# A change to a kernel

A Trainium2 kernel in raw Bass. Each change is traced through the code before it is run; then its result is given, and at the end why.

## The inputs

From the reference program:

~~~python
D_MODEL = 1024
BATCH = 1
SEQ = 512
DEPTH = 2
CTX_LEN = 256
GRID_W = 64
N_BRANCH = 4
BRANCH_W = D_MODEL // N_BRANCH
MLA_HEADS = 4
MLA_NOPE = 64
MLA_ROPE = 32
MLA_V = 64
MLA_Q_LORA = 256
MLA_KV_LORA = 128
ML_HEADS = 4
ML_DH = 64
ML_CONV = 3
ML_CHUNK = 64
GLA_HEADS = 4
GLA_DK = 32
GLA_DV = 64
GLA_RANK = 16
GLA_TAU = 16.0
GLA_CHUNK = 64
DIFF_HEADS = 4
DIFF_DQK = 32
DIFF_DV = 64
ROPE_DIM = 32
ROPE_BASE = 10000.0
Q_BLOCK = 128
N_EXPERTS = 16
EC_CAPACITY = 2
EXPERT_FF = 1408
NEG_BIG = -1e30
EPS = 1e-6
MLA_COLS = (MLA_Q_LORA, MLA_KV_LORA, MLA_ROPE)
ML_COLS = (2 * ML_HEADS * ML_DH, ML_HEADS * ML_DH, ML_HEADS * ML_DH, 2 * ML_HEADS, 2 * ML_HEADS)
GLA_COLS = (GLA_HEADS * GLA_DK, GLA_HEADS * GLA_DK, GLA_HEADS * GLA_DV, GLA_HEADS * GLA_DV, 2 * GLA_RANK)
DIFF_COLS = (DIFF_HEADS * 2 * DIFF_DQK, DIFF_HEADS * 2 * DIFF_DQK, DIFF_HEADS * DIFF_DV)
MIXER_COLS = (sum(MLA_COLS), sum(ML_COLS), sum(GLA_COLS), sum(DIFF_COLS))
N_IN = sum(MIXER_COLS)
~~~

The reference program's inputs, by name, type and shape:

~~~text
x: float32 [1, 512, 1024]
c: float32 [1, 1024]
ctx: float32 [1, 256, 1024]
c_ctx: float32 [1024]
w_ada: float32 [2, 1024, 6144]
b_ada: float32 [2, 6144]
g_mix_pre: float32 [2, 1024]
g_mix_post: float32 [2, 1024]
g_ffn_pre: float32 [2, 1024]
g_ffn_post: float32 [2, 1024]
w_in: float32 [2, 1024, 3024]
g_q_lat: float32 [2, 256]
w_uq: float32 [2, 256, 384]
g_kv_lat: float32 [2, 128]
w_ukv: float32 [2, 128, 512]
w_conv: float32 [2, 3, 512]
b_conv: float32 [2, 512]
b_igate: float32 [2, 2, 4]
b_fgate: float32 [2, 2, 4]
g_mlstm_out: float32 [2, 256]
w_alpha2: float32 [2, 2, 16, 128]
b_alpha: float32 [2, 2, 128]
g_gla_out: float32 [2, 256]
diff_lambda: float32 [2, 4, 32]
g_diff_out: float32 [2, 256]
w_branch: float32 [2, 4, 256, 1024]
w_gate: float32 [2, 1024, 4096]
b_gate: float32 [2, 4096]
w_out: float32 [2, 1024, 1024]
w_router: float32 [2, 1024, 16]
w_e_gate: float32 [2, 16, 1024, 1408]
w_e_up: float32 [2, 16, 1024, 1408]
w_e_down: float32 [2, 16, 1408, 1024]
~~~

## The kernel

This version passes the check below. Parts that the changes do not touch are left out, as marked.

~~~python
import math
from contextlib import ExitStack
import numpy as np
import concourse.bass as bass
from concourse import mybir
F32 = mybir.dt.float32
ALU = mybir.AluOpType
AF = mybir.ActivationFunctionType
AX = mybir.AxisListType
P = 128
D = 1024
KD = D // P
CTX, LAT = 256, 512
T = CTX + LAT
NT = T // P
CT = CTX // P
DEPTH = 2
NE = 16
FF = 1408
NF = FF // P
CAP_L, CAP_C = 2 * LAT // NE, 2 * CTX // NE
CAPS = CAP_L + CAP_C
EPS = 1e-6
NEG_BIG = -1e30
SLOTS = 3
SLOT = KD * 512
PIECES_ADA = 12
PIECES_EXP = 9
PIECES_IN, PIECES_MERGE = 7, 8 + 2
NEXT_ADA = lambda L: PIECES_ADA if L + 1 < DEPTH else 0
N_IN = [PIECES_ADA]
for _L in range(DEPTH):
    N_IN.append(N_IN[_L] + PIECES_IN + NEXT_ADA(_L) + PIECES_MERGE + PIECES_EXP * NE)
N_ADA = [0] + [N_IN[_L] + PIECES_IN for _L in range(DEPTH - 1)]
N_MERGE = [N_IN[_L] + PIECES_IN + NEXT_ADA(_L) for _L in range(DEPTH)]
N_EXP = [N_MERGE[_L] + PIECES_MERGE for _L in range(DEPTH)]
W_IN_SPLIT = (456, 512, 512, 304, 512, 512, 256)
_PACK = [("g_mix_pre", 8), ("g_ffn_pre", 8), ("g_mix_post", 8), ("g_ffn_post", 8), ("b_ada", 48),
# ... lines 39 to 41 left out
PK = {}
# ... lines 43 to 46 left out
PACK_W = _at
_CONST = [("ident", 128), ("ones", 128), ("m_fwd", 128), ("m_bwd", 128), ("heads", 4), ("cos", 64), ("sin", 64),
          ("iota", 64), ("tokens", NT), ("resets", 768), ("rows", 1024), ("eps", 1)]
CO = {}
# ... lines 51 to 54 left out
CONST_W = _at
def constants():
    c = np.zeros((P, CONST_W), np.float32)
    def put(name, a):
        s, w = CO[name]
        c[:a.shape[0], s:s + w] = a
# ... lines 61 to 76 left out
    rows = np.zeros((8, 8, P), np.float32)
    rows[np.arange(8), np.arange(8)] = 1
# ... lines 79 to 81 left out
class Order:
    def __init__(self, eng, sems, own):
        self.eng, self.sems, self.own = eng, sems, own
        self.n, self.k, self.per, self.e = {}, {}, {}, None
    def value(self, name, add):
        if self.e is None:
            self.n[name] = self.n.get(name, 0) + add
            return self.n[name]
        self.k[name] = self.k.get(name, 0) + add
        return self.e * self.per[name] + (self.n.get(name, 0) + self.k[name])
    def seq(self, ins):
        ins.then_inc(self.sems[self.own], 1)
        self.eng.wait_ge(self.sems[self.own], self.value(self.own, 1))
    def nth(self, name, by=1):
        return self.value(name, by)
    def begin(self, e, per):
        self.e, self.per, self.k = e, per, {}
    def finish_loop(self, iterations):
        assert self.k == self.per, (self.own, self.k, self.per)
        for name, k in self.per.items():
            self.n[name] = self.n.get(name, 0) + iterations * k
def hybrid_layers(nc, I, out, stop=None):
    ctx = ExitStack()
    with ctx:
        def sb(name, cols):
            return ctx.enter_context(nc.sbuf_tensor(name, [P, cols], F32))
        X = sb("X", NT * D)[:, :].rearrange("p (t d) -> p t d", t=NT)
        HT = sb("HT", KD * T)[:, :].rearrange("p (k t) -> p k t", k=KD)
# ... lines 110 to 114 left out
        WORK_W = 16896
        work = sb("work", WORK_W)
        YT = YTr.rearrange("p (b i t) -> p b i t", b=4, i=2)
        idx = ctx.enter_context(nc.sbuf_tensor("idx", [P, 2], mybir.dt.uint32))
        first_row = [CTX if L == DEPTH - 1 else 0 for L in range(DEPTH)]
        xn_rows = [nc.dram_tensor(f"xn_rows{L}", (T - first_row[L], D), F32, kind="Internal").ap() for L in range(DEPTH)]
        f_rows = [nc.dram_tensor(f"f_rows{L}", (T - first_row[L], D), F32, kind="Internal").ap() for L in range(DEPTH)]
        banks = [ctx.enter_context(nc.psum_tensor(f"bank{i}", [P, 512], F32)) for i in range(8)]
        def cc(name):
            s, w = CO[name]
            return const[:, s:s + w]
        def pk(name):
            s, w = PK[name]
            return packs[:, s:s + w]
        ident, ones = cc("ident"), cc("ones")
# ... lines 130 to 137 left out
        sems = {n: ctx.enter_context(nc.semaphore(n)) for n in names}
        def ada_pieces(L):
            return [(512, KD, I["w_ada"][L, :, 512 * p:512 * (p + 1)].rearrange("(k p) n -> p k n", p=P)) for p in range(PIECES_ADA)]
        def in_pieces(L):
            out_, s = [], 0
            for w in W_IN_SPLIT:
                out_.append((w, KD, I["w_in"][L, :, s:s + w].rearrange("(k p) n -> p k n", p=P)))
                s += w
            return out_
        def merge_pieces(L):
            out_ = []
            for half in range(2):
                for n in range(4):
                    c0 = n * D + half * 512
                    out_.append((512, KD, I["w_gate"][L, :, c0:c0 + 512].rearrange("(k p) n -> p k n", p=P)))
            for half in range(2):
                out_.append((512, KD, I["w_out"][L, :, 512 * half:512 * half + 512].rearrange("(k p) n -> p k n", p=P)))
            return out_
        EXP_W = (512, 512, 512, 512, 384, 384)
        EXP_DOWN = (4, 4, 3)
        def slot(n, w=512, k=KD):
            s = (n % SLOTS) * SLOT
            return ring[:, s:s + k * w].rearrange("p (k n) -> p k n", k=k)
        w_in = [sems[f"w_in{i}"] for i in range(SLOTS)]
        def landings(n):
            return 16 * (n // SLOTS + 1)
        marks = {}
        rings = {"a": [(0, (0, 1, 2))], "d": [(0, (3, 4, 5))]}
        def ring_bank(kind, n):
            start, of = [r for r in rings[kind] if r[0] <= n][-1]
            return banks[of[(n - start) % len(of)]]
        def segs(L, queries=False):
            return [(CTX, LAT)] if (L == DEPTH - 1 and queries) else [(CTX, LAT), (0, CTX)]
        def qtiles(L):
            return list(range(CT if L == DEPTH - 1 else 0, NT))
        def area(start, cols):
            assert start + cols <= WORK_W, (start, cols)
            return work[:, start:start + cols]
        def views(spec):
            at, d = 0, {}
            for n, w in spec:
                d[n] = area(at, w)
                at += w
            return d
        V_N = views([("xn", NT * D), ("junk", D)])
# ... lines 183 to 198 left out
        RAW = 4 * 772
# ... lines 200 to 260 left out
        e_xs = area(o, KD * CAPS).rearrange("p (k j) -> p k j", k=KD)
        o += KD * CAPS
        e_hid = area(o, FF)
        o += FF
        e_hidT = area(o, NF * CAPS).rearrange("p (f j) -> p f j", f=NF)
        o += NF * CAPS
        e_sg = area(o, 2 * 512).rearrange("p (b n) -> p b n", b=2)
# ... lines 268 to 294 left out
        s_sel = small[:, 504:506]
        def parts(n, cap):
            if cap != 64:
                return [(cap, 0, n)]
            return [(P, 0, n - 256)] + ([(64, n - 256, 256)] if n < 512 else [])
        block = ctx.enter_context(nc.Block())
        piece_done = {}
        PER_E = {"dve": {}, "act": {}, "pe": {}}
        @block.tensor
        def _(pe):
            c = Order(pe, sems, None)
            st = {"a": 0, "d": 0, "pv": 0}
            def job(kind):
                n = st[kind]
                start, of = rings[kind][-1]
                if n - start >= len(of):
                    pe.wait_ge(sems[kind + "_free"], n - len(of) + 1)
                st[kind] = n + 1
                return ring_bank(kind, n)
            def ring_a(of):
                pe.wait_ge(sems["a_free"], st["a"])
                rings["a"].append((st["a"], of))
            def used(n, kind="a"):
                piece_done[n] = (kind + "_done", st[kind])
            def fm(w, c0, M, off, n):
                b = job("a")
                for k in range(KD):
                    ins = pe.matmul(b[0:M, 0:n], w[:, k, c0:c0 + M], HT[:, k, off:off + n], start=(k == 0), stop=(k == KD - 1))
                ins.then_inc(sems["a_done"], 1)
            def tm(w, c0, n, t):
                b = job("a")
                for k in range(KD):
                    ins = pe.matmul(b[:, 0:n], HT[:, k, t * P:(t + 1) * P], w[:, k, c0:c0 + n], start=(k == 0), stop=(k == KD - 1))
                ins.then_inc(sems["a_done"], 1)
            def transpose_tiles(kind, src, tiles, rows=P):
                b = job(kind)
                for i, t in enumerate(tiles):
                    ins = pe.transpose(b[0:rows, i * P:(i + 1) * P], src(t), ident)
                ins.then_inc(sems[kind + "_done"], 1)
            def seg_tiles(off, n):
                return range(off // P, (off + n) // P)
            def norm_transposes(L, xn):
                pe.wait_ge(sems["xn"], c.nth("xn", 1))
                for k in range(KD):
                    for off, n in SEG:
                        transpose_tiles("a", lambda t: xn[:, t, k * P:(k + 1) * P], seg_tiles(off, n))
                pe.wait_ge(sems["a_free"], st["a"])
# ... lines 342 to 357 left out
            def finish_transposes(y):
                pe.wait_ge(sems["y_ready"], c.nth("y_ready"))
                for i in range(2):
                    for off, n in QS:
                        transpose_tiles("d", lambda t: y[:, t, i * P:(i + 1) * P], seg_tiles(off, n))
# ... lines 363 to 407 left out
                def scores(it):
                    for m in range(maps):
                        for off, n in key_pieces(it[1]):
                            b = job("a")
                            pe.matmul(b[:, 0:n], q(it, m), k(it, m, off, n), start=True, stop=True).then_inc(sems["a_done"], 1)
                        marks[("S", L, maps, it, m)] = st["a"]
                def turn(i, it):
                    pe.wait_ge(sems["att_p"], c.nth("att_p"))
                    if maps == 2:
                        pe.wait_ge(sems["att_a"], c.nth("att_a"))
                    keys = range(sum(n for _, n in key_pieces(it[1])) // P)
                    for first in range(0, len(keys), 4):
                        transpose_tiles("d", lambda t: p(it, i % 2)[:, t * P:(t + 1) * P], keys[first:first + 4])
                    marks[("T", L, maps, it)] = st["d"]
                def weigh(it):
                    pe.wait_ge(sems["d_free"], st["d"])
                    b = job("d")
                    keys = range(sum(n for _, n in key_pieces(it[1])) // P)
                    for t in keys:
                        ins = pe.matmul(b[:, 0:64], PT[:, t * P:(t + 1) * P], v[:, t, it[0], :],
                                        start=(t == 0), stop=(t == len(keys) - 1))
                    ins.then_inc(sems["d_done"], 1)
# ... lines 430 to 464 left out
                def products(h, j):
                    hp = (h % 2) * 64
                    for off, n in (QS if j < CT else QS[:1]):
                        b = job("d")
                        pe.matmul(b[:, 0:n], m_qk[hp:hp + 64, 2 + h // 2, j * P:(j + 1) * P],
                                       m_qk[hp:hp + 64, h // 2, off:off + n], start=True, stop=True).then_inc(sems["d_done"], 1)
# ... lines 471 to 531 left out
                    def scores(t):
                        b = job("d")
                        pe.matmul(b[:, :].rearrange("p (h c) -> p h c", h=4), g_ki[:, t * P:(t + 1) * P],
                                       g_qm[:, :, t * P:(t + 1) * P], start=True, stop=True).then_inc(sems["d_done"], 1)
# ... lines 536 to 566 left out
                def q(it, m):
                    g = it[0] * 2 + m
                    return d_q[(g % 4) * 32:(g % 4) * 32 + 32, g // 4, it[1] * P:(it[1] + 1) * P]
                def k(it, m, off, n):
                    g = it[0] * 2 + m
                    return d_k[(g % 4) * 32:(g % 4) * 32 + 32, g // 4, off:off + n]
                attention(L, [(h, t) for h in range(4) for t in QT], 2, q, k, lambda it, b: d_P[:, b, 0, :], d_PT, d_v)
                finish_transposes(d_y)
            def merge(L):
                pe.wait_ge(sems["d_free"], st["d"])
                n0 = N_MERGE[L]
                pe.wait_ge(sems["pack_in"], 16 * (2 * L + 2))
                for half in range(2):
                    for n_ in range(4):
                        n = n0 + half * 4 + n_
                        pe.wait_ge(w_in[(n) % SLOTS], landings(n))
                        w = slot(n)
                        for d4 in range(4):
                            dt = half * 4 + d4
                            for off, ln in QS:
                                fm(w, d4 * P, P, off, ln)
# ... lines 588 to 593 left out
                pe.wait_ge(sems["mg_sum"], c.nth("mg_sum"))
                for half in range(2):
                    n = n0 + 8 + half
                    pe.wait_ge(w_in[(n) % SLOTS], landings(n))
                    w = slot(n)
# ... lines 599 to 604 left out
            def gate_rows(diag):
                for _ in QS:
                    pe.wait_ge(sems["diag"], c.nth("diag"))
                    for half in range(2):
                        b = job("a")
                        for k in range(4):
                            ins = pe.matmul(b[:, k * P:(k + 1) * P], ones, diag[:, half * 4 + k, :], start=True, stop=True)
                        ins.then_inc(sems["a_done"], 1)
            def moe(L):
# ... lines 614 to 621 left out
                for off, n in QS:
                    b = job("d")
                    for i, t in enumerate(seg_tiles(off, n)):
                        ins = pe.transpose(b[0:NE, i * P:(i + 1) * P], e_aff[:, t, :], ident)
                    ins.then_inc(sems["d_done"], 1)
                pe.wait_ge(sems["pos"], c.nth("pos"))
                b = job("d")
                for t in QT:
                    ins = pe.transpose(b[:, t * NE:(t + 1) * NE], e_mk[0:NE, t * P:(t + 1) * P], ident[0:NE, 0:NE])
                ins.then_inc(sems["d_done"], 1)
                pe.wait_ge(sems["a_free"], st["a"])
                pe.wait_ge(sems["d_free"], st["d"])
                cap = CAPS if len(QS) == 2 else CAP_L
                two = cap == 64
                n0 = N_EXP[L]
                def choose():
                    pe.wait_ge(sems["sel"], c.nth("sel"))
                    for t in QT:
                        ins = pe.matmul(banks[5][0:cap, 0:2], e_sel[:, t, 0:cap], e_ta[:, t, :], start=(t == QT[0]), stop=(t == QT[-1]))
                    if two:
                        for t in QT:
                            ins = pe.matmul(banks[5][64:64 + cap, 0:2], e_sel[:, t, 0:cap], e_ta[:, t, :],
                                            start=(t == QT[0]), stop=(t == QT[-1]))
                    ins.then_inc(sems["chosen"], 1)
                def turn_rows():
                    pe.wait_ge(sems["rows_in"], c.nth("rows_in", 16))
                    pe.nop(nofuse=True)
                    for k in range(KD):
                        ins = pe.transpose(banks[2 + k // 4][:, (k % 4) * cap:(k % 4 + 1) * cap], e_rows[0:cap, k * P:(k + 1) * P],
                                           ident[0:cap, 0:cap])
                    ins.then_inc(sems["rows_t"], 1)
                def expert(e, last):
                    def wpiece(i):
                        n = n0 + i
                        pe.wait_ge(sems[f"w_in{n % SLOTS}"], (e * 3 + (n // SLOTS + 1)) * 16)
                    def gate_up(g):
                        for u in range(2):
                            wpiece(2 * g + u)
                            n = EXP_W[2 * g + u]
                            w = slot(n0 + 2 * g + u, n)
                            for k in range(KD if two else 0):
                                b = banks[(0, 2, 0)[g] + u]
                                pe.matmul(b[0:64, 0:256], e_xs[:, k, 0:64], w[:, k, 0:256], start=(k == 0), stop=(k == KD - 1))
                                ins = pe.matmul(b[64:128, 0:n - 256], e_xs[:, k, 0:64], w[:, k, 256:n],
                                                start=(k == 0), stop=(k == KD - 1))
                            for k in range(0 if two else KD):
                                ins = pe.matmul(banks[(0, 2, 0)[g] + u][0:cap, 0:n], e_xs[:, k, 0:cap], w[:, k, :],
                                                start=(k == 0), stop=(k == KD - 1))
                            ins.then_inc(sems["gu"], 1)
                    def turn_hidden(g):
                        pe.wait_ge(sems["hid"], c.nth("hid"))
                        pe.nop(nofuse=True)
                        b = banks[(4, 5, 4)[g]]
                        for j in range(2 if two else 0):
                            rows = P if 4 * g + 2 + j < NF else 64
                            ins = pe.transpose(b[:, j * P:j * P + rows], e_hid[0:rows, 512 * g + j * P:512 * g + (j + 1) * P],
                                               ident[0:rows, 0:rows])
                        for i, f in enumerate(range(4 * g, min(4 * g + 4, NF)) if not two else ()):
                            ins = pe.transpose(banks[(4, 5, 4)[g]][:, i * cap:(i + 1) * cap], e_hid[0:cap, f * P:(f + 1) * P],
                                               ident[0:cap, 0:cap])
                        ins.then_inc(sems["hid_t"], 1)
                    def down(i):
                        pe.wait_ge(sems["hid_f"], c.nth("hid_f"))
                        wpiece(6 + i)
                        kk = EXP_DOWN[i]
                        w = slot(n0 + 6 + i, 1024, kk)
                        for k in range(kk):
                            f = 4 * i + k
                            at = 4 * i + ((0, 2, 1, 3)[k] if two else k)
                            for half in range(2):
                                lo = 64 * half if two else 0
                                ins = pe.matmul(banks[6 + half][lo:lo + cap, :], e_hidT[:, at, 0:cap], w[:, k, half * 512:half * 512 + 512],
                                                start=(f == 0), stop=(f == NF - 1))
                        ins.then_inc(sems["ys"], 1)
                    pe.wait_ge(sems["xs"], c.nth("xs"))
                    gate_up(0)
                    if not last:
                        choose()
                    gate_up(1)
                    turn_hidden(0)
                    gate_up(2)
                    if not last:
                        pe.wait_ge(sems["idx_next"], c.nth("idx_next"))
                    turn_hidden(1)
                    if not last:
                        turn_rows()
                    pe.wait_ge(sems["ys_a"], c.nth("ys_a"))
                    pe.wait_ge(sems["ys_d"], c.nth("ys_d"))
                    down(0)
                    turn_hidden(2)
                    down(1)
                    down(2)
                choose()
                turn_rows()
                pe.wait_ge(sems["idx_next"], c.nth("idx_next"))
                per = {"xs": 1, "sel": 1, "idx_next": 1, "rows_in": 16, "ys_a": 1, "ys_d": 1, "hid": 3, "hid_f": 3}
                with pe.Fori(0, NE - 1) as e:
                    c.begin(e, per)
                    expert(e, False)
                    c.e = None
                c.finish_loop(NE - 1)
                expert(NE - 1, True)
                pe.wait_ge(sems["ys_a"], c.nth("ys_a"))
                pe.wait_ge(sems["ys_d"], c.nth("ys_d"))
            pe.wait_ge(sems["const_in"], 16)
            for L in range(DEPTH):
                SEG, QS, QT = segs(L), segs(L, True), qtiles(L)
                pe.wait_ge(sems["pack_in"], 16 * (2 * L + 1))
                if L == 0:
                    pe.wait_ge(sems["silc"], c.nth("silc"))
                    for p in range(PIECES_ADA + 1):
                        ada(L, p)
                norm_transposes(L, V_N["xn"].rearrange("p (t d) -> p t d", t=NT))
                mla(L)
                mlstm(L)
                gla(L)
                diff(L)
                merge(L)
                gate_rows(o_diag)
                QALL, SEG = SEG, QS
# ... lines 742 to 746 left out
        def _(act):
            c = Order(act, sems, "act_order")
            st = {"a": 0}
            def do(*a, **kw):
                c.seq(act.activation(*a, **kw))
            def copy(dst, src):
                c.seq(act.activation(dst, src, AF.Copy))
            def bank():
                return ring_bank("a", c.n["a_done"] - 1)
# ... lines 756 to 769 left out
            def norm_stats(L, junk, tiles, first):
                if not first:
                    act.wait_ge(sems["layer_done"], c.nth("layer_done"))
                for t in tiles:
                    do(junk, X[:, t, :], AF.Square, accum_out=s_ssq[:, t:t + 1])
                act.sem_inc(sems["ssq"], 1)
                root("ms", s_rt, s_ms, "rt")
            def root(need, dst, src, ready):
                act.wait_ge(sems[need], c.nth(need))
                do(dst, src, AF.Sqrt)
                act.sem_inc(sems[ready], 1)
            def norm_mod(L, s):
                for k in range(KD):
                    for off, n in SEG:
                        act.wait_ge(sems["a_done"], c.nth("a_done"))
                        b = bank()
                        j = 0 if off else 1
                        do(HT[:, k, off:off + n], b[:, 0:n], AF.Identity, scale=s_A[:, s, j, k:k + 1], bias=s_B[:, s, j, k:k + 1])
                        act.sem_inc(sems["a_free"], 1)
            def softplus_parts(dst, src, need, ready):
                act.wait_ge(sems[need], c.nth(need))
                do(dst, src, AF.Abs)
                do(dst, dst, AF.Exp, scale=-1.0)
                do(dst, dst, AF.Ln, bias=ones[0:dst.shape[0], 0:1])
                act.sem_inc(sems[ready], 1)
# ... lines 795 to 875 left out
            def finish():
                root("hs_ms", s_hs[:, 2, :], s_hs[:, 1, :], "hs_rt")
                act.wait_ge(sems["branch_done"], c.nth("branch_done"))
            def mlstm(L):
# ... lines 880 to 904 left out
                for h in range(4):
# ... lines 906 to 914 left out
                    for j in range(NT):
# ... lines 916 to 918 left out
                        for d in range(2):
                            ts = ml_tiles(L, d, j)
                            for lat, (lo, hi) in enumerate(((0, CT), (CT, NT))):
                                r = [t for t in ts if lo <= t < hi]
                                if r:
                                    a, z = r[0] * P, (r[-1] + 1) * P
                                    do(m_W[:, j % 2, d, a:z], mb[(d, lat)][:, a - lo * P:z - lo * P], AF.Exp, scale=-1.0,
                                       bias=m_gE[:, (d * NT + j) * 8 + 4 * d + h:(d * NT + j) * 8 + 4 * d + h + 1])
                        act.sem_inc(sems["ml_w"], 1)
# ... lines 928 to 930 left out
            def gla(L):
# ... lines 932 to 947 left out
                for t in range(NT):
# ... lines 949 to 951 left out
                    if t in QT:
                        do(YT[:, 2, t // 3, (t % 3) * 256:(t % 3) * 256 + 256], b[:, 256:512], AF.Silu)
                    act.sem_inc(sems["a_free"], 1)
                for d in range(2):
# ... lines 956 to 1002 left out
            def merge(L):
                i = 0
                for half in range(2):
                    for n_ in range(4):
                        for d4 in range(4):
                            for off, ln in QS:
# ... lines 1009 to 1012 left out
                                do(g_gb[:, i % 2, 0:ln], b[:, 0:ln], AF.Sigmoid,
                                   bias=pk("b_gate")[:, n_ * 8 + half * 4 + d4:n_ * 8 + half * 4 + d4 + 1])
                                act.sem_inc(sems["a_free"], 1)
                                act.sem_inc(sems["gate"], 1)
                                i += 1
                act.wait_ge(sems["mg_prod"], c.nth("mg_prod", 2))
                for half in range(2):
                    for t in QT:
                        act.wait_ge(sems["a_done"], c.nth("a_done"))
                        b = bank()
                        do(o_junk[:, 0:512], b[:, :], AF.Square, accum_out=s_ssq2[:, half, t:t + 1])
                        copy(o_y[:, t, half * 512:half * 512 + 512], b[:, :])
                        act.sem_inc(sems["a_free"], 1)
                act.sem_inc(sems["yo"], 1)
                root("ms", s_rt, s_ms, "rt")
                rows(o_row)
            def rows(row):
                for i in range(len(QS)):
                    if i:
                        act.wait_ge(sems["row_free"], c.nth("row_free"))
                    for half in range(2):
                        act.wait_ge(sems["a_done"], c.nth("a_done"))
                        b = bank()
                        copy(row[:, half * 512:half * 512 + 512], b[:, :])
                        act.sem_inc(sems["a_free"], 1)
                    act.sem_inc(sems["grow"], 1)
            def moe(L):
                act.wait_ge(sems["rt_max"], c.nth("rt_max"))
                do(e_aff[:, QT[0]:NT, :], e_aff[:, QT[0]:NT, :], AF.Exp)
                act.sem_inc(sems["rt_exp"], 1)
                cap = CAPS if len(QS) == 2 else CAP_L
                def hidden(g):
                    act.wait_ge(sems["gu"], c.nth("gu"))
                    n = EXP_W[2 * g]
                    for rows, c0, c1 in parts(n, cap):
                        do(e_sg[0:rows, g % 2, c0:c1], banks[(0, 2, 0)[g]][0:rows, c0:c1], AF.Silu)
                    act.sem_inc(sems["silu"], 1)
                    c.nth("gu")
                def turned(g):
                    act.wait_ge(sems["hid_t"], c.nth("hid_t"))
                    n = min(4, NF - 4 * g)
                    copy(e_hidT[:, 4 * g:4 * g + n, 0:cap], banks[(4, 5, 4)[g]][:, 0:n * cap].rearrange("p (f j) -> p f j", f=n))
                    act.sem_inc(sems["hid_f"], 1)
                def expert():
                    hidden(0)
                    hidden(1)
                    turned(0)
                    hidden(2)
                    turned(1)
                    turned(2)
                    act.wait_ge(sems["idx_now"], c.nth("idx_now"))
                    act.wait_ge(sems["ys"], c.nth("ys", 3))
                    do(e_ys[0:cap, 0:512], banks[6][0:cap, :], AF.Copy, scale=s_sel[0:cap, 1:2])
                    act.sem_inc(sems["ys_a"], 1)
                act.sem_inc(sems["ys_a"], 1)
                per = {"gu": 6, "hid_t": 3, "idx_now": 1, "ys": 3, "act_order": 7 + (cap == 64)}
                with act.Fori(0, NE) as e:
                    c.begin(e, per)
                    expert()
                    c.e = None
                c.finish_loop(NE)
                for t in QT:
                    if t == QT[0]:
                        act.wait_ge(sems["f_back"], c.nth("f_back", 16))
                    do(e_junk, facc[:, t, :], AF.Square, accum_out=s_ssq[:, t:t + 1])
                act.sem_inc(sems["ssq"], 1)
                root("ms", s_rt, s_ms, "rt")
                rows(e_row)
            act.wait_ge(sems["const_in"], 16)
            act.wait_ge(sems["x_in"], 48)
            for L in range(DEPTH):
                SEG, QS, QT = segs(L), segs(L, True), qtiles(L)
                act.wait_ge(sems["pack_in"], 16 * (2 * L + 1))
                if L == 0:
                    do(s_sc, s_cs, AF.Silu)
                    act.sem_inc(sems["silc"], 1)
                    for p in range(PIECES_ADA + 1):
# ... lines 1090 to 1097 left out
                SEG = QS
# ... lines 1099 to 1102 left out
        def _(dve):
            c = Order(dve, sems, "dve_order")
            st = {"d": 0}
            S = c.seq
            def bank():
                return ring_bank("d", c.n["d_done"] - 1)
            def tt(o_, a, b, op):
                S(dve.tensor_tensor(o_, a, b, op))
            def ts(o_, a, s1, op0, s2=None, op1=None):
                if op1 is None:
                    S(dve.tensor_scalar(o_, a, s1, None, op0))
                else:
                    S(dve.tensor_scalar(o_, a, s1, s2, op0, op1))
            def copy(o_, a):
                S(dve.tensor_copy(o_, a))
            def stt(o_, a, s, b, op0, op1):
                S(dve.scalar_tensor_tensor(out=o_, in0=a, scalar=s, in1=b, op0=op0, op1=op1))
            def scan(o_, a, b, init, op0, op1):
                S(dve.tensor_tensor_scan(o_, a, b, init, op0, op1))
            def norm_apply(xn, tiles, src):
                dve.wait_ge(sems["ssq"], c.nth("ssq"))
                t0 = tiles[0]
                ts(s_ms[:, t0:NT], s_ssq[:, t0:NT], 1.0 / D, ALU.mult, EPS, ALU.add)
                dve.sem_inc(sems["ms"], 1)
                dve.wait_ge(sems["rt"], c.nth("rt"))
                S(dve.reciprocal(s_r[:, t0:NT], s_rt[:, t0:NT]))
                if xn is not None:
                    for t in tiles:
                        ts(xn[:, t, :], src[:, t, :], s_r[:, t:t + 1], ALU.mult)
                    dve.sem_inc(sems["xn"], 1)
            def modulation(L):
                dve.wait_ge(sems["mod"], c.nth("mod"))
                b_ada = pk("b_ada").unsqueeze(2).to_broadcast([P, 48, 2])
                tt(s_mod, s_mod, b_ada, ALU.add)
                for s in range(2):
                    pre = pk(("g_mix_pre", "g_ffn_pre")[s])
                    post = pk(("g_mix_post", "g_ffn_post")[s])
                    for j in range(2):
                        stt(s_A[:, s, j, :], s_mod[:, 24 * s + 8:24 * s + 16, j], 1.0, pre, ALU.add, ALU.mult)
                        tt(s_G[:, s, j, :], s_mod[:, 24 * s + 16:24 * s + 24, j], post, ALU.mult)
                        copy(s_B[:, s, j, :], s_mod[:, 24 * s:24 * s + 8, j])
            def rope(x, t, groups, tmp):
                def tab(name):
                    v = cc(name)[:, (t - CT) * 16:(t - CT + 1) * 16].rearrange("p (a f) -> p a f", a=2)
                    return v.unsqueeze(1).to_broadcast([P, groups, 2, 8]) if groups > 1 else v
# ... lines 1148 to 1163 left out
            def attention(L, items, maps, p, PT, y, scale):
                def maxima(i, it):
                    ks = key_pieces(it[1])
                    for m in range(maps):
                        end = marks[("S", L, maps, it, m)]
                        dve.wait_ge(sems["a_done"], end)
                        for x, (off, n) in enumerate(ks):
                            b = ring_bank("a", end - len(ks) + x)
                            S(dve.tensor_reduce(s_mx[:, i % 2, m, x:x + 1], b[:, 0:n], AX.X, ALU.max))
                        if len(ks) == 2:
                            tt(s_mx[:, i % 2, m, 0:1], s_mx[:, i % 2, m, 0:1], s_mx[:, i % 2, m, 1:2], ALU.max)
                        ts(s_nb[:, i % 2, m:m + 1], s_mx[:, i % 2, m, 0:1], -scale, ALU.mult)
                        dve.sem_inc(sems["att_max"], 1)
                def sums(i, it, m):
                    r = s_rs[:, i % 2, m:m + 1]
                    if len(key_pieces(it[1])) == 2:
                        tt(r, s_sum[:, i % 2, m, 0:1], s_sum[:, i % 2, m, 1:2], ALU.add)
                    else:
                        copy(r, s_sum[:, i % 2, m, 0:1])
                    S(dve.reciprocal(r, r))
                def combine(i, it):
                    n = sum(n for _, n in key_pieces(it[1]))
                    dve.wait_ge(sems["att_p"], c.nth("att_p"))
                    for m in range(maps):
                        sums(i, it, m)
                    if maps == 2:
                        tt(s_rs[:, i % 2, 1:2], s_rs[:, i % 2, 1:2], s_lam[:, 4:5], ALU.mult)
                        ts(p(i % 2, 1)[:, 0:n], p(i % 2, 1)[:, 0:n], s_rs[:, i % 2, 1:2], ALU.mult)
                        stt(p(i % 2, 0)[:, 0:n], p(i % 2, 0)[:, 0:n], s_rs[:, i % 2, 0:1], p(i % 2, 1)[:, 0:n],
                            ALU.mult, ALU.subtract)
                        dve.sem_inc(sems["att_a"], 1)
                def turned(it):
                    n = sum(n for _, n in key_pieces(it[1]))
                    for at in range(0, n, 512):
                        ln = min(512, n - at)
                        dve.wait_ge(sems["d_done"], c.nth("d_done"))
                        b = bank()
                        copy(PT[:, at:at + ln], b[:, 0:ln])
                        dve.sem_inc(sems["d_free"], 1)
                def result(i, it):
                    dve.wait_ge(sems["d_done"], c.nth("d_done"))
                    b = bank()
                    o_ = y[:, it[1], it[0] * 64:it[0] * 64 + 64]
                    if maps == 1:
                        ts(o_, b[:, 0:64], s_rs[:, i % 2, 0:1], ALU.mult)
                    else:
                        copy(o_, b[:, 0:64])
                    dve.sem_inc(sems["d_free"], 1)
# ... lines 1212 to 1234 left out
            def finish(br, y, gain, factor=1.0):
                dve.sem_inc(sems["y_ready"], 1)
                for i in range(2):
                    for off, n in QS:
                        dve.wait_ge(sems["d_done"], c.nth("d_done"))
                        b = bank()
                        if gain is None:
                            copy(YT[:, br, i, off:off + n], b[:, 0:n])
                        else:
                            ts(YT[:, br, i, off:off + n], b[:, 0:n], gain[:, i:i + 1], ALU.mult, factor, ALU.mult)
                        dve.sem_inc(sems["d_free"], 1)
                dve.sem_inc(sems["branch_done"], 1)
# ... lines 1247 to 1294 left out
                    def runs(src):
                        if d == 0:
                            return [src[:, 0:T]]
                        return [src[:, CTX - 1::-1], src[:, T - 1:CTX - 1:-1]]
                    def last():
                        return 0
# ... lines 1301 to 1352 left out
            def gated(y, br):
                for t in QT:
                    tt(y[:, t, :], y[:, t, :], YT[:, br, t // 3, (t % 3) * 256:(t % 3) * 256 + 256], ALU.mult)
# ... lines 1356 to 1433 left out
            def merge(L):
                i = 0
                for half in range(2):
                    for n_ in range(4):
                        for d4 in range(4):
                            dt = half * 4 + d4
                            for off, ln in QS:
                                dve.wait_ge(sems["d_done"], c.nth("d_done"))
# ... lines 1442 to 1463 left out
            def residual(s, y, row, diag):
                for i, (off, n) in enumerate(QS):
                    j = 0 if off else 1
                    for k in range(KD):
                        ts(diag[:, k, :], ident, s_G[:, s, j, k:k + 1], ALU.mult)
                    dve.sem_inc(sems["diag"], 1)
                    dve.wait_ge(sems["grow"], c.nth("grow"))
# ... lines 1471 to 1520 left out
            def moe(L):
# ... lines 1522 to 1529 left out
                def select(e):
                    copy(s_pc[:, 0, t0:NT], e_pos[:, t0:NT, bass.ds(e, 1)].squeeze(2))
                    copy(e_ta[:, t0:NT, 1], e_aff[:, t0:NT, bass.ds(e, 1)].squeeze(2))
                    for off, n in QS:
                        a, b = off // P, (off + n) // P
                        w0, cp = (0, CAP_L) if off else (CAP_L, CAP_C)
                        tt(e_sel[:, a:b, w0:w0 + cp], cc("iota")[:, 0:cp].unsqueeze(1).to_broadcast([P, b - a, cp]),
                           s_pc[:, 0, a:b].unsqueeze(2).to_broadcast([P, b - a, cp]), ALU.is_equal)
                    dve.sem_inc(sems["sel"], 1)
                def next_chosen():
                    dve.wait_ge(sems["chosen"], c.nth("chosen"))
                    copy(idx[0:cap, 0:1], banks[5][0:cap, 0:1])
                    copy(s_sel[0:both, 0:1], banks[5][0:both, 1:2])
                    dve.sem_inc(sems["idx_next"], 1)
                def now_chosen():
                    copy(idx[0:cap, 1:2], idx[0:cap, 0:1])
                    copy(s_sel[0:both, 1:2], s_sel[0:both, 0:1])
                    dve.sem_inc(sems["idx_now"], 1)
                def tokens():
                    dve.wait_ge(sems["rows_t"], c.nth("rows_t"))
                    for off, n in QS:
                        j, at, cp = (0, 0, CAP_L) if off else (1, CAP_L, CAP_C)
                        for q in range(2):
                            tt(e_xs[:, 4 * q:4 * q + 4, at:at + cp],
                               banks[2 + q][:, 0:4 * cap].rearrange("p (k j) -> p k j", k=4)[:, :, at:at + cp],
                               s_A[:, 1, j, 4 * q:4 * q + 4].unsqueeze(2).to_broadcast([P, 4, cp]), ALU.mult)
                        x = e_xs[:, :, at:at + cp]
                        tt(x, x, s_B[:, 1, j, :].unsqueeze(2).to_broadcast([P, KD, cp]), ALU.add)
                    dve.sem_inc(sems["xs"], 1)
                def hidden(g):
                    dve.wait_ge(sems["silu"], c.nth("silu"))
                    dve.wait_ge(sems["gu"], c.nth("gu", 2))
                    n = EXP_W[2 * g]
                    for rows, c0, c1 in parts(n, cap):
                        tt(e_hid[0:rows, 512 * g + c0:512 * g + c1], e_sg[0:rows, g % 2, c0:c1],
                           banks[(0, 2, 0)[g] + 1][0:rows, c0:c1], ALU.mult)
                    dve.sem_inc(sems["hid"], 1)
                def expert(e, last):
                    if not last:
                        select(e + 1)
                    hidden(0)
                    if not last:
                        next_chosen()
                    hidden(1)
                    hidden(2)
                    if not last:
                        tokens()
                    dve.wait_ge(sems["ys"], c.nth("ys", 3))
                    ts(e_ys[0:cap, 512:1024], banks[7][both - cap:both, :], s_sel[both - cap:both, 1:2], ALU.mult)
                    dve.sem_inc(sems["ys_d"], 1)
                    if not last:
                        dve.wait_ge(sems["scat"], c.nth("scat", 16))
                        now_chosen()
                select(0)
                next_chosen()
                tokens()
                now_chosen()
                dve.sem_inc(sems["ys_d"], 1)
                per = {"silu": 3, "gu": 6, "chosen": 1, "rows_t": 1, "ys": 3, "scat": 16,
                       "dve_order": 2 + len(QS) + 2 + 3 + (cap == 64) + 3 * len(QS) + 1 + 2}
                with dve.Fori(0, NE - 1) as e:
                    c.begin(e, per)
                    expert(e, False)
                    c.e = None
# ... lines 1594 to 1602 left out
            for L in range(DEPTH):
                SEG, QS, QT = segs(L), segs(L, True), qtiles(L)
# ... lines 1605 to 1614 left out
                SEG = QS
        @block.gpsimd
        def _(pool):
            c = Order(pool, sems, "pool_order")
            def moe(L):
# ... lines 1620 to 1628 left out
                def gather():
                    pool.wait_ge(sems["idx_next"], c.nth("idx_next"))
                    pool.nop(nofuse=True)
                    pool.indirect_dma_start(e_rows[0:cap, :], None, xn_rows[L][:, :],
                                            bass.IndirectOffsetOnAxis(idx[0:cap, 0:1], 0)).then_inc(sems["rows_in"], 16)
                def scatter():
                    pool.wait_ge(sems["idx_now"], c.nth("idx_now"))
                    pool.wait_ge(sems["ys_a"], c.nth("ys_a"))
                    pool.wait_ge(sems["ys_d"], c.nth("ys_d"))
                    pool.nop(nofuse=True)
                    pool.indirect_dma_start(f_rows[L][:, :], bass.IndirectOffsetOnAxis(idx[0:cap, 1:2], 0), e_ys[0:cap, :], None,
                                            compute_op=ALU.add).then_inc(sems["scat"], 16)
                    pool.wait_ge(sems["scat"], c.nth("scat", 16))
                gather()
                c.nth("ys_a")
                c.nth("ys_d")
                per = {"idx_next": 1, "rows_t": 1, "idx_now": 1, "ys_a": 1, "ys_d": 1, "scat": 16}
                with pool.Fori(0, NE - 1) as e:
                    c.begin(e, per)
                    pool.wait_ge(sems["rows_t"], c.nth("rows_t"))
                    gather()
# ... lines 1650 to 1655 left out
            for L in range(DEPTH):
                for h in range(4):
                    for j in range(NT):
                        pool.wait_ge(sems["ml_w"], c.nth("ml_w"))
                        for d in range(2):
                            if j not in ml_tiles(L, d, j):
                                continue
                            w = m_W[:, j % 2, d, j * P:(j + 1) * P]
# ... lines 1664 to 1668 left out
        def need(eng, n):
            if n in piece_done:
                name, v = piece_done[n]
                eng.wait_ge(sems[name], v)
            else:
                L = max(L for L in range(DEPTH) if N_EXP[L] <= n)
                i = n - (N_IN[L + 1] - SLOTS)
                assert 0 <= i < SLOTS
                eng.wait_ge(sems["ys"], (L + 1) * NE * 3 - (SLOTS - 1 - i))
        @block.sync
        def _(sp):
# ... lines 1680 to 1684 left out
            def stream(n, w, kk, src):
                if n >= SLOTS:
                    need(sp, n - SLOTS)
                sp.dma_start(slot(n, w, kk), src).then_inc(sems[f"w_in{n % SLOTS}"], 16)
            for i, (w, kk, src) in enumerate(ada_pieces(0)):
                stream(N_ADA[0] + i, w, kk, src)
            for L in range(DEPTH):
                if L:
                    sp.wait_ge(sems["layer_done"], 2 * L)
                    sp.dma_start(packs[:, :], I["pack"][L]).then_inc(sems["pack_in"], 16)
                for i, (w, kk, src) in enumerate(in_pieces(L)):
                    stream(N_IN[L] + i, w, kk, src)
                if L + 1 < DEPTH:
# ... lines 1698 to 1704 left out
                def piece(e, i):
                    if i < 6:
                        s = (i // 2) * 512
                        src = I[("w_e_gate", "w_e_up")[i % 2]][L, e, :, s:s + EXP_W[i]].rearrange("(k p) n -> p k n", p=P)
                        sp.dma_start(slot(n0 + i, EXP_W[i]), src).then_inc(sems[f"w_in{(n0 + i) % SLOTS}"], 16)
                    else:
                        r = (i - 6) * 512
                        kk = EXP_DOWN[i - 6]
                        src = I["w_e_down"][L, e, r:r + kk * P, :].rearrange("(k p) n -> p k n", p=P)
                        sp.dma_start(slot(n0 + i, 1024, kk), src).then_inc(sems[f"w_in{(n0 + i) % SLOTS}"], 16)
                def freed(e, i):
                    i -= SLOTS
                    if i < 0:
                        i, e = i + PIECES_EXP, e - 1
                    if i < 6:
                        sp.wait_ge(sems["gu"], e * 6 + (L * NE * 6 + i + 1))
                    else:
                        sp.wait_ge(sems["ys"], e * 3 + (L * NE * 3 + i - 6 + 1))
                for i in range(PIECES_EXP):
                    if i < SLOTS:
# ... lines 1725 to 1735 left out
def key_pieces(t):
    return [(0, CTX)] if t < CT else [(0, 512), (512, T - 512)]
def ml_tiles(L, d, j):
    first = CT if L == DEPTH - 1 else 0
    if d == 0:
        ts = range(j, NT)
    elif j < CT:
        ts = list(range(0, j + 1)) + list(range(CT, NT))
    else:
        ts = range(CT, j + 1)
    return [t for t in ts if t >= first]
def ml_last(d, t):
    if d == 0:
        return t
    return CT - 1 if t < CT else NT - 1
def gla_chunk(d, i):
    nc_ = CTX // 64
    if d == 0:
        return i
    return nc_ - 1 - i if i < nc_ else T // 64 - 1 - (i - nc_)
def _cols(a, n):
    return np.asarray(a).reshape(n, P).T
def pack_layer(I, L):
    p = np.zeros((P, PACK_W), np.float32)
    def put(name, a):
        s, w = PK[name]
        p[:a.shape[0], s:s + w] = a
# ... lines 1763 to 1782 left out
def order_w_in(w):
    L = w.shape[0]
# ... lines 1785 to 1796 left out
def kernel(**inputs):
    import concourse.bacc as bacc
    from concourse.bass_utils import run_bass_kernel_spmd as run
    I = {k: np.ascontiguousarray(v) for k, v in inputs.items()}
# ... lines 1801 to 1808 left out
    aps = {n: nc.dram_tensor(f"in_{n}", a.shape, F32, kind="ExternalInput").ap() for n, a in arrays.items()}
    out = nc.dram_tensor("out_x", (1, LAT, D), F32, kind="ExternalOutput").ap()
# ... lines 1811 to 1814 left out
~~~

## The check

Each version is built for the chip and then run in the instruction-level simulator with its race detector on. The run must end, and the outputs must be finite and agree with the reference within bounds. A version can fail by a data race, a semaphore race, a deadlock, NaN or inf, wrong values, a read of memory that it has not written, or a refusal by the build. The simulator fills memory that was never written with NaN and refuses most reads of bytes that still belong to an earlier tile.

## Change 1, to the kernel above

~~~diff
--- before.py
+++ after.py
@@ -664,9 +664,13 @@
                                 pe.matmul(b[0:64, 0:256], e_xs[:, k, 0:64], w[:, k, 0:256], start=(k == 0), stop=(k == KD - 1))
                                 ins = pe.matmul(b[64:128, 0:n - 256], e_xs[:, k, 0:64], w[:, k, 256:n],
                                                 start=(k == 0), stop=(k == KD - 1))
-                            for k in range(0 if two else KD):
-                                ins = pe.matmul(banks[(0, 2, 0)[g] + u][0:cap, 0:n], e_xs[:, k, 0:cap], w[:, k, :],
-                                                start=(k == 0), stop=(k == KD - 1))
+                            for f in range(0 if two else n // P):
+                                b = banks[(0, 2, 0)[g] + u]
+                                for k in range(KD):
+                                    for half in range(2):
+                                        lo, c0 = 64 * half, f * P + 64 * half
+                                        ins = pe.matmul(b[lo:lo + 64, f * cap:(f + 1) * cap], w[:, k, c0:c0 + 64], e_xs[:, k, 0:cap],
+                                                        start=(k == 0), stop=(k == KD - 1))
                             ins.then_inc(sems["gu"], 1)
                     def turn_hidden(g):
                         pe.wait_ge(sems["hid"], c.nth("hid"))
@@ -676,12 +680,10 @@
                             rows = P if 4 * g + 2 + j < NF else 64
                             ins = pe.transpose(b[:, j * P:j * P + rows], e_hid[0:rows, 512 * g + j * P:512 * g + (j + 1) * P],
                                                ident[0:rows, 0:rows])
-                        for i, f in enumerate(range(4 * g, min(4 * g + 4, NF)) if not two else ()):
-                            ins = pe.transpose(banks[(4, 5, 4)[g]][:, i * cap:(i + 1) * cap], e_hid[0:cap, f * P:(f + 1) * P],
-                                               ident[0:cap, 0:cap])
                         ins.then_inc(sems["hid_t"], 1)
                     def down(i):
-                        pe.wait_ge(sems["hid_f"], c.nth("hid_f"))
+                        if two or i:
+                            pe.wait_ge(sems["hid_f"], c.nth("hid_f"))
                         wpiece(6 + i)
                         kk = EXP_DOWN[i]
                         w = slot(n0 + 6 + i, 1024, kk)
@@ -698,23 +700,28 @@
                     if not last:
                         choose()
                     gate_up(1)
-                    turn_hidden(0)
+                    if two:
+                        turn_hidden(0)
+                    else:
+                        pe.wait_ge(sems["hid_f"], c.nth("hid_f"))
                     gate_up(2)
                     if not last:
                         pe.wait_ge(sems["idx_next"], c.nth("idx_next"))
-                    turn_hidden(1)
+                    if two:
+                        turn_hidden(1)
                     if not last:
                         turn_rows()
                     pe.wait_ge(sems["ys_a"], c.nth("ys_a"))
                     pe.wait_ge(sems["ys_d"], c.nth("ys_d"))
                     down(0)
-                    turn_hidden(2)
+                    if two:
+                        turn_hidden(2)
                     down(1)
                     down(2)
                 choose()
                 turn_rows()
                 pe.wait_ge(sems["idx_next"], c.nth("idx_next"))
-                per = {"xs": 1, "sel": 1, "idx_next": 1, "rows_in": 16, "ys_a": 1, "ys_d": 1, "hid": 3, "hid_f": 3}
+                per = {"xs": 1, "sel": 1, "idx_next": 1, "rows_in": 16, "ys_a": 1, "ys_d": 1, "hid_f": 3} | ({"hid": 3} if two else {})
                 with pe.Fori(0, NE - 1) as e:
                     c.begin(e, per)
                     expert(e, False)
@@ -1044,7 +1051,10 @@
                 def hidden(g):
                     act.wait_ge(sems["gu"], c.nth("gu"))
                     n = EXP_W[2 * g]
-                    for rows, c0, c1 in parts(n, cap):
+                    if cap != 64:
+                        m = (n // P) * cap
+                        do(e_sg[:, g % 2, 0:m], banks[(0, 2, 0)[g]][:, 0:m], AF.Silu)
+                    for rows, c0, c1 in parts(n, cap) if cap == 64 else ():
                         do(e_sg[0:rows, g % 2, c0:c1], banks[(0, 2, 0)[g]][0:rows, c0:c1], AF.Silu)
                     act.sem_inc(sems["silu"], 1)
                     c.nth("gu")
@@ -1056,16 +1066,18 @@
                 def expert():
                     hidden(0)
                     hidden(1)
-                    turned(0)
+                    if cap == 64:
+                        turned(0)
                     hidden(2)
-                    turned(1)
-                    turned(2)
+                    if cap == 64:
+                        turned(1)
+                        turned(2)
                     act.wait_ge(sems["idx_now"], c.nth("idx_now"))
                     act.wait_ge(sems["ys"], c.nth("ys", 3))
                     do(e_ys[0:cap, 0:512], banks[6][0:cap, :], AF.Copy, scale=s_sel[0:cap, 1:2])
                     act.sem_inc(sems["ys_a"], 1)
                 act.sem_inc(sems["ys_a"], 1)
-                per = {"gu": 6, "hid_t": 3, "idx_now": 1, "ys": 3, "act_order": 7 + (cap == 64)}
+                per = {"gu": 6, "idx_now": 1, "ys": 3, "act_order": 4 + 4 * (cap == 64)} | ({"hid_t": 3} if cap == 64 else {})
                 with act.Fori(0, NE) as e:
                     c.begin(e, per)
                     expert()
@@ -1560,10 +1572,16 @@
                     dve.wait_ge(sems["silu"], c.nth("silu"))
                     dve.wait_ge(sems["gu"], c.nth("gu", 2))
                     n = EXP_W[2 * g]
-                    for rows, c0, c1 in parts(n, cap):
+                    if cap != 64:
+                        f = n // P
+                        tt(e_hidT[:, 4 * g:4 * g + f, 0:cap], e_sg[:, g % 2, 0:f * cap].rearrange("p (f j) -> p f j", f=f),
+                           banks[(0, 2, 0)[g] + 1][:, 0:f * cap].rearrange("p (f j) -> p f j", f=f), ALU.mult)
+                        dve.sem_inc(sems["hid_f"], 1)
+                    for rows, c0, c1 in parts(n, cap) if cap == 64 else ():
                         tt(e_hid[0:rows, 512 * g + c0:512 * g + c1], e_sg[0:rows, g % 2, c0:c1],
                            banks[(0, 2, 0)[g] + 1][0:rows, c0:c1], ALU.mult)
-                    dve.sem_inc(sems["hid"], 1)
+                    if cap == 64:
+                        dve.sem_inc(sems["hid"], 1)
                 def expert(e, last):
                     if not last:
                         select(e + 1)
~~~

### Trace

1. Hunks in diff order.
   - `gate_up`, the `not two` branch: the product becomes transposed. The stationary operand is `w[:, k, c0:c0 + 64]`, the moving one `e_xs[:, k, 0:cap]`, the output `b[lo:lo + 64, f * cap:(f + 1) * cap]` in banks 0 to 3.
   - `turn_hidden`: the `not two` transposes into banks 4 and 5 go.
   - `down`: the `hid_f` wait is skipped for `i == 0` when not `two`.
   - PE `expert`: `turn_hidden` runs only when `two`; otherwise one `hid_f` wait stands before `gate_up(2)`. PE `per` changes.
   - ACT `hidden`: one Silu over `e_sg[:, g % 2, 0:m]`. `turned` runs only for cap 64. `per` changes.
   - DVE `hidden`: writes `e_hidT` directly and increments `hid_f`; `hid` is incremented only for cap 64.

2. Which layer takes the new path? `CAP_L` = 64, `CAP_C` = 32, `CAPS` = 96. Layer 0 has two entries in `QS`, so `cap` = 96 and `two` is False. Layer 1 has one entry, so cap = 64 and the old path runs. The new path is layer 0 only, experts 0 to 15.

3. New matmul shapes. With n = 512, f runs 0 to 3 and columns end at 4*96 = 384, or 1536 bytes of a 2048-byte bank. With n = 384, f runs 0 to 2 and ends at 288. `c0` reaches 448 and 320, each plus 64 inside the slot width n. K is 128 on both operands, M is 64 and N is 96. Output partitions start at 0 and 64, which are column-tile starts. Legal.

4. Does `start` clear a live partial sum? At f = 0, k = 0 the two halves clear bits on partitions 0-63 and 64-127 respectively. These are different quadrants, and the Trainium skill's PSUM page makes groups in different quadrants of one bank independent. At f = 1, k = 0 the bits of the whole bank are cleared, but group f = 0 has ended at k = 7 and only bits are cleared, not data. At f = 3 the same holds. Values survive.

5. Values. `b[lo + r, f*cap + j]` holds feature `f*P + lo + r` for slot j. DVE writes `e_hidT[:, 4 * g:4 * g + f, 0:cap]`, so g = 2 fills 8 to 10. `down(i)` reads `at = 4*i + k`: 0-3, 4-7, 8-10. The layout agrees, and all 128 partitions are written by the two halves before Silu and the product read them.

6. Counts. ACT does three Silus and one copy, so `act_order` is 4, which matches 4 + 0. For cap 64, `parts` gives 1, 1 and 2 Silus, plus three copies and the `e_ys` copy: 8, matching 4 + 4. DVE still has three products per expert at cap 96, so its unchanged `dve_order` holds. PE waits `hid_f` once before `gate_up(2)`, once in `down(1)` and once in `down(2)`: 3, matching `per`. No `hid` wait remains in layer 0 and no `hid` increment either, so layer 1 starts both at zero. `hid_t` is likewise untouched in layer 0.

7. `e_sg` reuse: can ACT `hidden(2)` overwrite half 0 while DVE `hidden(0)` reads it? ACT waits for `gu` 5 of the expert, which PE raises in `gate_up(2)`, after `pe.wait_ge(sems["hid_f"], ...)` for the first increment. DVE raises that after `hidden(0)`, whose `tt` waits its own completion through `S`. Ordered. The same wait covers the refill of banks 0 and 1.

8. `e_hidT` reuse: DVE of expert e + 1 writes after its own `dve.wait_ge(sems["ys"], c.nth("ys", 3))` of expert e, so `down` has finished reading. Within one expert, `down(0)` follows the early `hid_f` wait, and `down(1)` and `down(2)` wait for the second and third. Closed by `if two or i:`.

9. Waits lost with the removed blocks. In the old order, `turn_hidden(1)` began with `pe.wait_ge(sems["hid"], c.nth("hid"))`, the second `hid` of the expert, raised by DVE after `hidden(1)` had read bank 3 and after ACT's Silu of g = 1 had read bank 2. `turn_rows()` came after that, and it writes `banks[2 + k // 4]`, that is banks 2 and 3. In the new order, what orders `turn_rows()` behind the readers of banks 2 and 3?

10. PE on expert 0, layer 0, new order: wait `xs` 1; `gate_up(0)` into banks 0, 1; `choose()` into bank 5; `gate_up(1)` into banks 2, 3; wait `hid_f` 1; `gate_up(2)` into banks 0, 1; wait `idx_next` 2; `turn_rows()` waits `rows_in` 32 and transposes into banks 2, 3 columns 0 to 383.
    - `hid_f` 1 is raised at the end of DVE `hidden(0)`. It says nothing of `hidden(1)`.
    - `idx_next` 2 is raised in `next_chosen()`, which DVE calls after `hidden(0)` and before `hidden(1)`.
    - `rows_in` 32 comes from the gather, whose waits are `rows_t` 1 and `idx_next` 2; both precede `hidden(1)`.
    - Pieces 4 and 5 in `gate_up(2)` need `w_in` landings. The stream's `freed` waits for `gu` 2 and `gu` 3, which PE itself raises. No reader is involved.
    - The waits on `ys_a` and `ys_d` stand after `turn_rows()` and refer to the preceding expert.

11. The readers: ACT `do(e_sg[:, g % 2, 0:m], banks[(0, 2, 0)[g]][:, 0:m], AF.Silu)` with g = 1 reads bank 2 columns 0-383 after `gu` 3. DVE `tt(e_hidT[:, 4 * g:4 * g + f, 0:cap], ...` with g = 1 reads bank 3 columns 0-383 after `silu` 2 and `gu` 4. DVE then raises `hid_f` 2, and PE first waits for that in `down(1)`, later than `turn_rows()`. Could PE's own earlier waits carry it? PE's last observation of DVE is `idx_next` 2, one item before the read. ACT's g = 1 Silu reaches PE only through that DVE product. Neither reader is ordered before the transposes.

12. The overlap is whole: the same partitions, the same columns, the same banks. The Trainium skill's PSUM page says TensorE writing a bank and quadrant while another engine reads it collides, without arbitration. The unseen pool lines 1650-1655 follow the gather in the loop body and cannot put a wait on PE before this gather's `rows_in`. Expert 7 repeats the pattern with `idx_next` 9 and `rows_in` 144. Expert 15 skips `turn_rows()`, so the pair does not occur there.

13. Remaining places: `choose()` writes bank 5, which layer 0 no longer uses for hidden transposes, and `next_chosen` reads it before `idx_next`. `tokens()` reads banks 2 and 3 after `rows_t` and precedes `xs`, so the next `gate_up(1)` is safe. No cycle appears: DVE `hidden(1)` itself waits only for `gu` and `silu`, and of DVE's steps PE needs only earlier ones.

14. Weighing: shapes, values and counts hold. The single fault is the lost `hid` wait between the g = 1 readers of banks 2 and 3 and `turn_rows()`, unordered from expert 0 of layer 0. Even if the gather's latency usually hides it, no wait orders it. The forecast is a data race on PSUM banks 2 and 3.

Verdict before the run: it fails with a data race (chance of passing: 5 in 100).

### Result

The version failed with a data race.

~~~text
PsumBankConflict: PSUM bank conflict (core 0): PE WRITE(bank2) and the earlier Activation READ(bank2) both use PSUM bank 2, partitions 0-31, and nothing orders them: the earlier instruction is Activation instruction #518 and engine PE is only synchronized with Activation instructions through #517.
Prior Instruction I-9552 : ACT Activation wait:S[gu]>=R[Activation_tmp_9549] out=[dt.float32@work_set+13984:[[16896, 128], [1, 384]]] in=[dt.float32@bank2_set:[[512, 128], [1, 384]], 0, 1, 0] func=ActivationFunctionType.Silu  update:S[act_order]++1
Current Instruction I-4078 :  PE Matmult out=[dt.float32@bank2_set:[[512, 128], [1, 96]]] in=[dt.float32@const_set:[[2507, 96], [1, 96]], dt.float32@work_set+7756:[[16896, 96], [1, 128]]] start_tensor_calc=True stop_tensor_calc=True is_transpose=True tile_size=(128, 128) tile_position=(0, 0) 
~~~

## Trying a fix

Steps 9 to 12 found this: the bank2 WRITE by PE is a `turn_rows()` transpose, and Activation instruction #518 is the g = 1 Silu with 384 columns. The first `hid_f` wait covers Activation only through #517; the second stands too late, in `down(1)`.

~~~diff
--- before.py
+++ after.py
@@ -683,5 +683,5 @@
                         ins.then_inc(sems["hid_t"], 1)
                     def down(i):
-                        if two or i:
+                        if two or i == 2:
                             pe.wait_ge(sems["hid_f"], c.nth("hid_f"))
                         wpiece(6 + i)
@@ -710,4 +710,6 @@
                     if two:
                         turn_hidden(1)
+                    else:
+                        pe.wait_ge(sems["hid_f"], c.nth("hid_f"))
                     if not last:
                         turn_rows()
~~~

The second `hid_f` wait moves before `turn_rows()`. DVE raises it after its bank 3 product, which waited for ACT's bank 2 Silu through `silu`, so both readers are ordered. PE still waits three times per expert, and `down(2)` keeps the third. DVE `hidden(1)` needs only `gu`, `silu` and `chosen` from PE's earlier work, so no cycle arises. A fault hidden later in the run remains the main risk. Chance of passing: 88 in 100.

The patched version passed the check.

The run confirms that the second `hid_f` wait orders both g = 1 readers before `turn_rows()`; the patched version was not run on a chip. This is a cure. `turn_rows()` and `down(0)` now follow the product of `hidden(1)`, as they did before change 1. The last expert skips `turn_rows()`, yet its `down(0)` now waits for that product too.

## Why change 1 failed

The Trainium skill's PSUM page states the rule: the hardware does not arbitrate when TensorE writes a bank and quadrant that another engine reads, so a wait has to. Before the change, the `hid` wait inside `turn_hidden(1)` supplied it, although it was there for the transposes of `e_hid`. Nothing orders the pair on a chip either, so harm is possible there; gather latency may often hide it (not run).

The trace in hindsight. The forecast was right, by the real cause. Steps 9 to 11 decided it: the lost `hid` wait, PE's remaining waits before `turn_rows()` all preceding `hidden(1)`, and ACT's Silu and DVE's product as unordered readers. The bank 3 pair is the same fault by the code; the message reports the bank 2 pair. The patched version keeps the shapes, layout and early `hid_f` wait of the change, and its pass agrees with steps 3 to 5 and 7. It moves the second `hid_f` wait, which steps 6 and 8 place in `down(1)`; those two rest on the code, which bears them out. Step 12 touched the left-out pool lines but did not rest on them.

To carry over. When a change removes a step, list what each wait inside the removed step also ordered, especially later PE writes into PSUM banks that ACT and DVE still read.
